# A change to a kernel

A Trainium2 kernel in Tile. Each change is traced through the code before it is run; then its result is given, and at the end why.

## The inputs

From the reference program:

~~~python
D_MODEL = 1024
BATCH = 1
SEQ = 512
DEPTH = 2
GRID_W = 64
CTX_LEN = 256
N_MIXERS = 4
HEAD_DIM = 64
GQA_HEADS = 16
GQA_KV_HEADS = 4
CONV_WIDTH = 31
DIFF_HEADS = 8
DIFF_V_DIM = 2 * HEAD_DIM
SWA_HEADS = 16
SWA_KV_HEADS = 4
WINDOW = 128
Q_BLOCK = 128
D_FF = 4 * D_MODEL
ROPE_THETA = 10000.0
EPS = 1e-6
NEG_INF = -1e30
kernel_name = 'hybrid_interleaved_dit_prefix_trunk'
_drawn_inputs = setup_inputs
def setup_inputs(seed: int = 0) -> dict:
    key = jax.random.key(seed)
    ks = iter(jax.random.split(key, 48))
    D = D_MODEL
    def nrm(shape, scale):
        return jax.random.normal(next(ks), shape, jnp.float32) * scale
    def gain(shape):
        return 1.0 + nrm(shape, 0.02)
    nA, nB, nC, nD = (_n_layers_of(m) for m in range(N_MIXERS))
    gqa_w = (GQA_HEADS + 2 * GQA_KV_HEADS) * HEAD_DIM
    swa_w = (SWA_HEADS + 2 * SWA_KV_HEADS) * HEAD_DIM
    return {
        'x': nrm((BATCH, SEQ, D), 1.0),
        'c': nrm((BATCH, D), 1.0),
        'ctx': nrm((BATCH, CTX_LEN, D), 1.0),
        'c_ctx': nrm((D,), 1.0),
        'norm1_g': gain((DEPTH, D)),
        'norm2_g': gain((DEPTH, D)),
        'mod_w': nrm((DEPTH, D, 6 * D), 0.5 * D ** -0.5),
        'mod_b': nrm((DEPTH, 6 * D), 0.02),
        'mlp_up': nrm((DEPTH, D, D_FF), D ** -0.5),
        'mlp_down': nrm((DEPTH, D_FF, D), D_FF ** -0.5),
        'gqa_w_qkv': nrm((nA, D, gqa_w), D ** -0.5),
        'gqa_q_g': gain((nA, HEAD_DIM)),
        'gqa_k_g': gain((nA, HEAD_DIM)),
        'gqa_w_o': nrm((nA, GQA_HEADS * HEAD_DIM, D), (GQA_HEADS * HEAD_DIM) ** -0.5),
        'conv_w_pw1': nrm((nB, D, 2 * D), D ** -0.5),
        'conv_b_pw1': nrm((nB, 2 * D), 0.02),
        'conv_w_dw': nrm((nB, CONV_WIDTH, D), CONV_WIDTH ** -0.5),
        'conv_b_dw': nrm((nB, D), 0.02),
        'conv_ln_g': gain((nB, D)),
        'conv_ln_b': nrm((nB, D), 0.02),
        'conv_w_pw2': nrm((nB, D, D), D ** -0.5),
        'conv_b_pw2': nrm((nB, D), 0.02),
        'diff_w_qkv': nrm((nC, D, 3 * DIFF_HEADS * DIFF_V_DIM), D ** -0.5),
        'diff_q_g': gain((nC, HEAD_DIM)),
        'diff_k_g': gain((nC, HEAD_DIM)),
        'diff_lam_q1': nrm((nC, HEAD_DIM), 0.1),
        'diff_lam_k1': nrm((nC, HEAD_DIM), 0.1),
        'diff_lam_q2': nrm((nC, HEAD_DIM), 0.1),
        'diff_lam_k2': nrm((nC, HEAD_DIM), 0.1),
        'diff_subln_g': gain((nC, DIFF_V_DIM)),
        'diff_w_o': nrm((nC, DIFF_HEADS * DIFF_V_DIM, D), (DIFF_HEADS * DIFF_V_DIM) ** -0.5),
        'swa_w_qkv': nrm((nD, D, swa_w), D ** -0.5),
        'swa_q_g': gain((nD, HEAD_DIM)),
        'swa_k_g': gain((nD, HEAD_DIM)),
        'swa_sink': nrm((nD, SWA_HEADS), 0.5),
        'swa_w_o': nrm((nD, SWA_HEADS * HEAD_DIM, D), (SWA_HEADS * HEAD_DIM) ** -0.5),
    }
def setup_inputs(seed=0):
    import zlib
    import numpy as np
    out = dict(_drawn_inputs(seed))
    spreads = {}
    factors = {'ctx': 5.129,
     'norm1_g': 8.0,
     'norm2_g': 4.345,
     'gqa_q_g': 8.0,
     'gqa_k_g': 8.0,
     'conv_b_pw1': 64.0,
     'conv_b_dw': 64.0,
     'conv_ln_g': 64.0,
     'conv_ln_b': 64.0,
     'conv_b_pw2': 64.0}
    for name, (base, spread) in spreads.items():
        noise = np.random.default_rng([zlib.crc32(name.encode()), seed]).standard_normal(out[name].shape)
        drawn = base * np.exp(spread * noise) if base else spread * noise
        out[name] = jnp.asarray(drawn.astype(out[name].dtype))
    for name, factor in factors.items():
        out[name] = (out[name] * factor).astype(out[name].dtype)
    return out
~~~

## The kernel

This version passes the check below. Parts that the changes do not touch are left out, as marked.

~~~python
from contextlib import ExitStack
import numpy as np
import concourse.bass as bass
import concourse.tile as tile
from concourse import mybir
from concourse._compat import with_exitstack
F32 = mybir.dt.float32
F32R = mybir.dt.float32r
AF = mybir.ActivationFunctionType
ALU = mybir.AluOpType
AX = mybir.AxisListType
PSUM = bass.MemoryType.PSUM
P = 128
D = 1024
NT = D // P
SEQ = 512
CTX = 256
DFF = 4096
HD = 64
NH = 16
NKV = 4
NKEY = CTX + SEQ
NKT = NKEY // P
TAPS = 31
PAD = TAPS // 2
EPS = 1e-6
NPH = 4
NGRP = D * NPH // P
NBLK = 7
SHUF = 2
OFFJ = 6
LASTD = 3
KVCUT = [2, 3, 4]
NU = 16
SPLIT = (3,)
POOLW = (11, 12, 13, 43, 44, 56)
WOT = ((4, 4, 0), (0, 0, 0))
FULL = [t for t in range(NKT) if t not in SPLIT]
B0 = 1
SHORT = (0, 1, 2, 4)
def taps_of(blocks):
    return [(NPH * sh + d + PAD, d, sh) for sh in range(-4, 5) for d in range(1 - NPH, NPH)
            if sh + 4 in blocks and 0 <= NPH * sh + d + PAD < TAPS]
ENDS = taps_of([0, 8])
ALL_ENDS = ENDS + taps_of([B0])
PAR = [("cc", 16), ("sel", 2), ("mask", 2), ("b01", 16), ("modb", 96), ("n1g", 16), ("n2g", 16), ("bpw1", 16), ("bdw", 8), ("lng", 8), ("lnb", 8), ("bpw2", 8), ("wend", NT * len(ALL_ENDS))]
POFF = {}
# ... lines 48 to 51 left out
NPAR = _o
HS = [slice(0, 256), slice(256, 512)]
CST = [("ident", P), ("cos", 4 * 32), ("sin", 4 * 32), ("qg", HD), ("kg", HD), ("i32", 32)]
COFF = {}
# ... lines 56 to 59 left out
NCST = _o
@with_exitstack
def trunk(ctx: ExitStack, tc: tile.TileContext, par, cst, xT, cT, modp, modt, wqkv, wo, up, down, pw1, wtoe, pw2, out):
    nc = tc.nc
    pers = ctx.enter_context(tc.tile_pool(name="pers", bufs=1))
    wraw = ctx.enter_context(tc.tile_pool(name="wraw", bufs=2))
    whl = ctx.enter_context(tc.tile_pool(name="whl", bufs=4))
    sm = ctx.enter_context(tc.tile_pool(name="sm", bufs=4))
    tp = ctx.enter_context(tc.tile_pool(name="tp", bufs=1))
    def tmp(n=512, dt=F32):
        return tp.tile([P, n], dt, tag="t", name="t", bufs=6)
    ps = ctx.enter_context(tc.tile_pool(name="ps", bufs=1, space=PSUM))
    rr = [0]
    def mm_bank():
        i = rr[0] % 5
        rr[0] += 1
        if i < 3:
            return ps.tile([P, 512], F32, tag="mm", name="mm", bufs=3)
        return ps.tile([P, 512], F32, tag="pv", name="pv", bufs=2)
    def sn_bank():
        return ps.tile([P, 512], F32, tag="sn", name="sn", bufs=3)
    def ms_bank():
        return ps.tile([P, 512], F32, tag="sn", name="sn", bufs=3)
    par_t = pers.tile([P, NPAR], F32, name="par_t")
    nc.sync.dma_start(par_t, par)
    def pcol(name, i=0, n=1):
        o, _ = POFF[name]
        return par_t[:, o + i:o + i + n]
    cst_t = pers.tile([P, NCST], F32, name="cst_t")
    ident = cst_t[:, 0:P]
    sel = pcol("sel", 0, 2)[0:4]
    ones = pers.tile([P, P], F32, name="ones")
    nc.vector.memset(ones, 1.0)
    inv_d = pers.tile([P, P], F32, name="inv_d")
    nc.vector.memset(inv_d, 1.0 / D)
    ones_r = pers.tile([P, P], F32R, name="ones_r")
    nc.scalar.copy(ones_r, ones)
    def act_set(name):
        tc.keep_in_program_order(nc.scalar.preload_act_table_set(name))
    act_set("natural_log_exp_and_others")
    sil = pers.tile([P, NT, 2], F32, name="sil")
    sil4 = pers.tile([P, NT * 4 + 96], F32R, name="sil4")
# ... lines 102 to 111 left out
    spare = [pers.tile([P, SEQ], F32, tag=f"{n}{j}", name="m2") for j in range(4, NT) for n in ("hh", "hl")]
    extra = [None, 0]
    def split_parts(raw, pos):
# ... lines 115 to 118 left out
        def part(i, eng=nc.gpsimd if pos in POOLW else nc.vector):
            hi = pool.tile([P, 1024], F32R, tag="whi", name="whi", bufs=4)
            lo = pool.tile([P, 1024], F32R, tag="wlo", name="wlo", bufs=4)
            r = raw[:, i * 1024:(i + 1) * 1024]
            nc.scalar.copy(hi, r)
            eng.tensor_tensor(out=lo, in0=r, in1=hi.bitcast(F32), op=ALU.subtract)
            res.append((hi, lo))
        def at(o, n):
            hi, lo = res[o // 1024]
            o %= 1024
            return hi[:, o:o + n], lo[:, o:o + n]
        return lambda *e: part(0, *e), lambda *e: part(1, *e), at
    def split(raw, pos):
        first, second, at = split_parts(raw, pos)
        first()
        second()
        return at
# ... lines 136 to 141 left out
    def mlp_order():
        seq = [("u", 0), ("u", 1)]
        for g in range(8):
            seq.append(("d", g))
            if g + 2 < 8:
                seq.append(("u", g + 2))
        return seq
    mlp_end = []
    def mlp_w(l):
        for kind, g in mlp_order():
            for i in range(2):
                wlist.append(up[l, 2 * g + i] if kind == "u" else down[l, g, i])
        mlp_end.append(len(wlist))
    mlp_w(0)
# ... lines 156 to 162 left out
    def w_load():
        raw = wraw.tile([P, 2048], F32, tag="raw", name="raw")
        nc.sync.dma_start(raw, wlist[wpos[0]])
        wpos[0] += 1
        return raw, wpos[0] - 1
    def w_fetch():
        if wpos[0] < len(wlist):
            wready.append(split(*w_load()))
    def w_next(ahead=1):
        while len(wready) < 1 + ahead and wpos[0] < len(wlist):
            w_fetch()
        return wready.pop(0)
    def w_prefetch(n):
        while len(wready) < n and wpos[0] < len(wlist):
            w_fetch()
    def rsqrt_small(v, n):
        s = sm.tile([P, 8], F32, tag="s1", name="s1")
        nc.scalar.activation(s[:, :n], v, AF.Ln)
        r0 = sm.tile([P, 8], F32, tag="s2", name="s2")
        nc.scalar.activation(r0[:, :n], s[:, :n], AF.Exp, scale=-0.5)
        t = sm.tile([P, 8], F32, tag="s3", name="s3")
        nc.vector.tensor_tensor(out=t[:, :n], in0=r0[:, :n], in1=r0[:, :n], op=ALU.mult)
        nc.vector.scalar_tensor_tensor(out=t[:, :n], in0=t[:, :n], scalar=-0.5, in1=v, op0=ALU.mult, op1=ALU.mult)
        r = sm.tile([P, 8], F32, tag="s4", name="s4")
        nc.vector.scalar_tensor_tensor(out=r[:, :n], in0=t[:, :n], scalar=1.5, in1=r0[:, :n], op0=ALU.add, op1=ALU.mult)
        return r
    def rstd_bcast(sqs, st, rb):
# ... lines 190 to 195 left out
        v = sm.tile([P, 8], F32, tag="s0", name="s0")
# ... lines 197 to 204 left out
    class SqAcc:
        def __init__(self, eng):
            self.t = [None, None]
            self.eng = eng
        def add(self, src, hf):
            s = tmp(256)
            nc.scalar.activation(s, src, AF.Square)
            if self.t[hf] is None:
                self.t[hf] = pers.tile([P, 256], F32, tag="sqa", name="sqa", bufs=4)
                self.eng.tensor_copy(self.t[hf], s)
            else:
                self.eng.tensor_tensor(out=self.t[hf], in0=self.t[hf], in1=s, op=ALU.add)
    def norm_half(sq, hf, A, B):
        if hf == 0:
            norm_half.sn = [sn_bank(), sn_bank()]
        rb = norm_half.sn[hf][:, 0:256]
        rstd_bcast([sq.t[hf]], norm_half.sn[hf][:, 256:258], rb)
        for j in range(NT):
            modulate(x[j][:, HS[hf]], rb, A(j), B(j), hh[j][:, HS[hf]], hl[j][:, HS[hf]], 256)
    def pair_gemm(evac, after, ticks=(0, 0, 0)):
# ... lines 225 to 240 left out
    def modulate(src, rb, A, B, hi, lo, n):
        t = tmp()
        nc.vector.scalar_tensor_tensor(out=t[:, :n], in0=src, scalar=A, in1=rb[:, :n], op0=ALU.mult, op1=ALU.mult)
        nc.scalar.activation(hi, t[:, :n], AF.Identity, bias=B)
        nc.vector.scalar_tensor_tensor(out=lo, in0=t[:, :n], scalar=B, in1=hi.bitcast(F32), op0=ALU.add, op1=ALU.subtract)
    def passes(acc, ahi, alo, bhi, blo, first, last):
        nc.tensor.matmul(acc, lhsT=ahi, rhs=bhi, start=first, stop=False)
        nc.tensor.matmul(acc, lhsT=ahi, rhs=blo, start=False, stop=False)
        nc.tensor.matmul(acc, lhsT=alo, rhs=bhi, start=False, stop=last)
    mcol = pers.tile([P, 12, NT], F32, name="mcol")
    gcol = pers.tile([P, 12, NT], F32, name="gcol")
    modi = {}
    sbc = pers.tile([P, D], F32, name="sbc")
    def mod_slot(l, v):
        return l * 6 + v
    mod_raw = []
    def mod_fetch():
        if len(mod_raw) + mod_pos[0] < len(mod_units):
            idx, b, i = mod_units[mod_pos[0] + len(mod_raw)]
            raw = wraw.tile([P, 1024], F32, tag="mraw", name="mraw", bufs=2)
            nc.sync.dma_start(raw, modt[idx, b, :, i * 1024:(i + 1) * 1024])
            mod_raw.append(raw)
    def mod_unit(raw, idx, b, i, pool):
        l, v = MODV[idx]
        s = mod_slot(l, v)
        if pool is not None:
            n = 1024
            nc.gpsimd.tensor_tensor(out=raw, in0=raw, in1=sbc, op=ALU.mult)
            while n > 32:
                n //= 2
                nc.gpsimd.tensor_tensor(out=raw[:, :n], in0=raw[:, :n], in1=raw[:, n:2 * n], op=ALU.add)
            o = idx * 128 + (2 * b + i) * 16
            nc.gpsimd.tensor_tensor(out=pool[:, o:o + 16], in0=raw[:, :16], in1=raw[:, 16:32], op=ALU.add)
            return
        part = sm.tile([P, 4], F32, tag="mp", name="mp")
# ... lines 276 to 283 left out
    def mod_final(l, v):
        s = mod_slot(l, v)
        mb = pcol("modb", l * 48 + v * 8, 8)
        nc.vector.tensor_tensor(out=mcol[:, s], in0=mcol[:, s], in1=mb, op=ALU.add)
        if v in (1, 4):
            g = pcol("n1g" if v == 1 else "n2g", l * 8, 8)
            nc.vector.scalar_tensor_tensor(out=gcol[:, s], in0=mcol[:, s], scalar=1.0, in1=g, op0=ALU.add, op1=ALU.mult)
    MODV = [(0, 2), (0, 3), (0, 4), (0, 5)] + [(1, v) for v in range(6)]
    mod_units = [(i, b, h) for i in range(10) for b in range(4) for h in range(2)]
    mod_pos = [0]
    def mod_run(k, pool=None):
        for _ in range(k):
            if mod_pos[0] < len(mod_units):
                while len(mod_raw) < 2 and len(mod_raw) + mod_pos[0] < len(mod_units):
                    mod_fetch()
                u = mod_units[mod_pos[0]]
                mod_pos[0] += 1
                mod_unit(mod_raw.pop(0), *u, pool)
                mod_fetch()
    def col(l, v, j):
        return mcol[:, mod_slot(l, v), j:j + 1]
    def acol(l, v, j):
        return gcol[:, mod_slot(l, v), j:j + 1]
    def relu2(mp, at, key, acc):
        r = tmp()
        nc.scalar.activation(r, acc, AF.Relu)
        ah = mp.tile([P, SEQ], F32R, tag="ah", name="ah", bufs=10)
        al = mp.tile([P, SEQ], F32R, tag="al", name="al", bufs=10)
        nc.scalar.activation(ah, r, AF.Square)
        a = tmp()
        nc.vector.tensor_tensor(out=a, in0=acc, in1=r, op=ALU.mult)
        nc.vector.tensor_tensor(out=al, in0=a, in1=ah.bitcast(F32), op=ALU.subtract)
        at[key] = (ah, al)
    def mlp(l, after):
        final = after is None
        sq = SqAcc(nc.vector)
        with tc.tile_pool(name=f"mlp{l}", bufs=1) as mp:
            at = {}
            extra[0], extra[1] = mp, mlp_end[l]
            for kind, g in mlp_order():
# ... lines 324 to 338 left out
                elif g < 7 or final:
                    for i in range(2):
                        w = w_next()
                        for m in range(4):
                            if m % 2 and l == 0:
                                mod_run(1)
                            j = i * 4 + m
                            parts = [slice(0, SEQ)]
                            if g == 7 and j == NT - 1:
                                parts = HS
                            for hs in parts:
                                acc = mm_bank()
                                for k in range(4):
# ... lines 352 to 355 left out
                                if g == 7:
                                    nc.sync.dma_start(out[:, j, hs], x[j][:, hs])
                else:
                    ws = [w_next(1), w_next(1)]
                    w_prefetch(2)
# ... lines 361 to 372 left out
    with ExitStack() as st0:
        ap = st0.enter_context(tc.tile_pool(name="ap", bufs=1))
        def mod_load(b, v, dst):
            res = []
            o = 0
            for t in dst:
                n = t.shape[1]
                nc.sync.dma_start(t, modp[b * 2 + v][:, o:o + n])
                res += [t[:, q:q + 512] for q in range(0, n, 512)]
                o += n
            return res
        def q4_pair():
            return [ap.tile([P, 1024], F32, tag="q4", name="mraw0", bufs=4) for _ in range(2)]
        mvq = {}
        def mod_prep(b, v, qs):
            for q in qs:
                raw = mraw0[b][v][q]
                hi = ap.tile([P, 512], F32R, tag="u", name="mhi", bufs=NU)
                lo = ap.tile([P, 512], F32R, tag="u", name="mlo", bufs=NU)
                nc.scalar.copy(hi, raw)
                eng = nc.vector if q % 2 or (b, v, q) == (0, 1, 2) else nc.gpsimd
                last = eng.tensor_tensor(out=lo, in0=raw, in1=hi.bitcast(F32), op=ALU.subtract)
                if eng is nc.gpsimd:
                    mvq["pool"] = last
                mvq[b, v, q] = hi, lo
        def mod_mv(b, v, qs):
            pr = mrow(b, v)[0:96]
            for q in qs:
                for e in range(2):
                    k = 2 * q + e
                    for i, w in enumerate(mvq[b, v, q]):
                        nc.tensor.matmul(pr, lhsT=sil4[:, 4 * k:4 * k + 96], rhs=w[:, e * 256:(e + 1) * 256],
                                         start=k == 0 and i == 0, stop=k == NT - 1 and i == 1)
        ab = pers.tile([P, 4, 2, 2, 2], F32, name="ab")
        kv_acc = [mm_bank() for _ in range(3)]
        def pv_bank():
            return ps.tile([P, 512], F32, tag="pv", name="pv", bufs=2)
        rbc = pv_bank()
        kv_acc.append(pv_bank())
        rr[0] = 5
        rbx = sn_bank()
        col_bank = sn_bank()
        row_bank = ms_bank()
        eps_t = pers.tile([P, 1], F32, name="eps_t")
        nc.vector.memset(eps_t, EPS)
        sh4 = pers.tile([P, 4 * 4 + 96], F32R, name="sh4")
        nc.gpsimd.memset(sh4[:, 16:].bitcast(F32), 0.0)
        def mrow(b, v):
            if v == 0 and b % 2:
                return col_bank[:, 256:512]
            return row_bank[:, v * 256:(v + 1) * 256]
        def mod_fin(b, v):
            rw = tmp()[0:4, 0:256]
            nc.scalar.copy(rw, mrow(b, v)[0:4])
            o = 8 + 8 * b + 4 * v
            for i in range(2):
                nc.tensor.matmul(col_bank[:, o + 2 * i:o + 2 * i + 2], lhsT=rw[:, i * P:(i + 1) * P], rhs=sel,
                                 start=True, stop=True)
            nc.vector.tensor_tensor(out=ab[:, b, v], in0=col_bank[:, o:o + 4].rearrange("p (i c) -> p i c", c=2),
                                    in1=pcol("b01", 4 * b + 2 * v, 2).unsqueeze(2).to_broadcast([P, 2, 2]), op=ALU.add)
            if v == 0:
                nc.vector.scalar_tensor_tensor(out=ab[:, b, 0], in0=ab[:, b, 0], scalar=1.0,
                                               in1=pcol("n1g", 2 * b, 2).unsqueeze(2).to_broadcast([P, 2, 2]),
                                               op0=ALU.add, op1=ALU.mult)
            else:
                nc.vector.tensor_scalar(out=ab[:, b, 1], in0=ab[:, b, 1], scalar1=-0.5, scalar2=None, op0=ALU.mult)
        def wide_rinv(acc, n, r):
            s = tmp()[:, :n]
            nc.scalar.activation(s, acc, AF.Ln, bias=eps_t)
            nc.scalar.activation(r, s, AF.Exp, scale=-0.5)
            t = tmp()[:, :n]
            nc.vector.tensor_tensor(out=t, in0=r, in1=r, op=ALU.mult)
            nc.vector.scalar_tensor_tensor(out=t, in0=acc, scalar=EPS, in1=t, op0=ALU.add, op1=ALU.mult)
            nc.vector.scalar_tensor_tensor(out=r, in0=t, scalar=-3.0, in1=r, op0=ALU.add, op1=ALU.mult)
            nc.vector.scalar_tensor_tensor(out=r, in0=acc, scalar=EPS, in1=r, op0=ALU.add, op1=ALU.mult)
        cx, cx2, x0 = [], [], []
        def load_c(i):
            t = ap.tile([P, 2 * CTX], F32, tag="u", name="cx", bufs=NU)
            nc.sync.dma_start(t, cT[:, i * 2 * CTX:(i + 1) * 2 * CTX])
            cx2.append(t)
            cx.extend([t[:, 0:CTX], t[:, CTX:2 * CTX]])
        def load_x(j):
            t = ap.tile([P, SEQ], F32, tag="kk", name="x0", bufs=8)
            nc.sync.dma_start(t, xT[:, j])
            x0.append(t)
        mraw0 = [[None, None] for _ in range(4)]
        raw0 = wraw.tile([P, 2048], F32, tag="raw", name="raw")
        early = [whl.tile([P, 1024], F32, tag=tag, name="m1", bufs=4) for tag in ("whi", "wlo")]
# ... lines 461 to 474 left out
        mraw0[0][1] = mod_load(0, 1, [wraw.tile([P, 1024], F32, tag="mraw", name="mraw", bufs=2) for _ in range(2)])
# ... lines 476 to 479 left out
        rbc_s = ap.tile([P, CTX], F32, name="rbc_s")
        rbx_s = ap.tile([P, SEQ], F32, tag="vt", name="rbx_s")
# ... lines 482 to 486 left out
        def targets(b, kinds="cx"):
            work = []
            for j in (2 * b, 2 * b + 1):
                if hh[j] is None:
                    hh[j] = pers.tile([P, SEQ], F32R, tag=f"hh{j}", name=f"hh{j}")
                    hl[j] = pers.tile([P, SEQ], F32R, tag=f"hl{j}", name=f"hl{j}")
                if "c" in kinds:
                    h = ap.tile([P, 2, CTX], F32R, tag="u", name="hc", bufs=NU)
                    hc[j] = h
                    work.append((cx[j], rbc_s, CTX, h[:, 0], h[:, 1], ab[:, b, 0, j % 2, 1:2], ab[:, b, 1, j % 2, 1:2]))
                work.append((x0[j], rbx_s, SEQ, hh[j], hl[j], ab[:, b, 0, j % 2, 0:1], ab[:, b, 1, j % 2, 0:1]))
            return sorted(work, key=lambda w: w[2])
        def scaled(b):
            for src, rb, n, hi, lo, A, B in targets(b):
                nc.scalar.activation(hi, src, AF.Identity, scale=A)
                nc.vector.scalar_tensor_tensor(out=lo, in0=src, scalar=A, in1=hi.bitcast(F32), op0=ALU.mult, op1=ALU.subtract)
        def shifted(b, kinds="cx"):
            work = targets(b, kinds)
            ts_ = []
            for src, rb, n, hi, lo, A, B in work:
                t = tmp()
                nc.scalar.activation(t[:, :n], src, AF.Identity, scale=A)
                ts_.append(t)
            for t, (src, rb, n, hi, lo, A, B) in zip(ts_, work):
                nc.vector.scalar_tensor_tensor(out=t[:, :n], in0=rb, scalar=B, in1=t[:, :n], op0=ALU.mult, op1=ALU.add)
            for t, (src, rb, n, hi, lo, A, B) in zip(ts_, work):
                nc.scalar.copy(hi, t[:, :n])
            for t, (src, rb, n, hi, lo, A, B) in zip(ts_, work):
                nc.vector.tensor_tensor(out=lo, in0=t[:, :n], in1=hi.bitcast(F32), op=ALU.subtract)
        def kv_gemm(b, ts_):
            for t in ts_:
                for j in (2 * b, 2 * b + 1):
                    w1, w2 = wkv[j // 4](j % 4 * 512, 512)
                    if t < 2:
                        a, c = hc[j][:, 0, t * P:(t + 1) * P], hc[j][:, 1, t * P:(t + 1) * P]
                    else:
                        a, c = hh[j][:, (t - 2) * P:(t - 1) * P], hl[j][:, (t - 2) * P:(t - 1) * P]
                    nc.tensor.matmul(kv_acc[t], lhsT=a, rhs=w1, start=j == 0, stop=False)
                    nc.tensor.matmul(kv_acc[t], lhsT=a, rhs=w2, start=False, stop=False)
                    nc.tensor.matmul(kv_acc[t], lhsT=c, rhs=w1, start=False, stop=False)
        tots = {}
        def squares(src, name):
            for s_ in src:
                if s_ is src[0]:
                    tots[name] = ap.tile([P, 512], F32, tag="u", name="tot", bufs=NU)
                    nc.scalar.activation(tots[name], s_, AF.Square)
                else:
                    sq = tmp()
                    nc.scalar.activation(sq, s_, AF.Square)
                    eng = nc.gpsimd if name == "c" else nc.vector
                    eng.tensor_tensor(out=tots[name], in0=tots[name], in1=sq, op=ALU.add)
                yield
        sqg = {"c": squares(cx2, "c"), "x": squares(x0, "x")}
        def sq_run(name, n):
            for _ in range(n):
                next(sqg[name], None)
        def stats():
            tot = tots["c"]
            for e in range(2):
                nc.tensor.matmul(rbc[:, :CTX], lhsT=inv_d, rhs=tot[:, e * CTX:(e + 1) * CTX], start=e == 0, stop=e == 1)
            nc.scalar.copy(mc, rbc[:, :CTX])
            tot = tots["x"]
            nc.tensor.matmul(rbx, lhsT=inv_d, rhs=tot, start=True, stop=True)
            nc.scalar.copy(mx, rbx)
        def stat_mms():
            tot = tots["c"]
            for t in range(2):
                for e in range(2):
                    nc.tensor.matmul(col_bank[:, t:t + 1], lhsT=tot[:, e * CTX + t * P:e * CTX + (t + 1) * P],
                                     rhs=inv_d[:, 0:1], start=e == 0, stop=e == 1)
            tot = tots["x"]
            for t in range(4):
                nc.tensor.matmul(col_bank[:, t + 2:t + 3], lhsT=tot[:, t * P:(t + 1) * P], rhs=inv_d[:, 0:1],
                                 start=True, stop=True)
        rcol = pers.tile([P, 8], F32, name="rcol")
        ecol = pers.tile([P, 8], F32, name="ecol")
        mc, mx = tmp(CTX), tmp()
        def stat_cols():
            v = sm.tile([P, 8], F32, tag="s0", name="s0")
            nc.vector.tensor_scalar(out=v[:, :NKT], in0=col_bank[:, 0:NKT], scalar1=EPS, scalar2=None, op0=ALU.add)
            nc.vector.tensor_scalar(out=ecol[:, :NKT], in0=v[:, :NKT], scalar1=EPS, scalar2=None, op0=ALU.mult)
            r = rsqrt_small(v[:, :NKT], NKT)
            nc.vector.tensor_copy(rcol[:, :NKT], r[:, :NKT])
        def sh_cols(b):
            s = sh4[:, 8 * b:8 * b + 8].rearrange("p (i q) -> p i q", q=4)
            nc.vector.tensor_copy(s[:, :, 0:2], ab[:, b, 1])
            nc.vector.tensor_tensor(out=s[:, :, 2:4], in0=ab[:, b, 1], in1=s[:, :, 0:2].bitcast(F32), op=ALU.subtract)
        def rinv_rows(rb, n, c):
            m = pcol("mask", c)
            l = ap.tile([P, 512], F32R, tag="u", name="lr", bufs=NU)
            nc.scalar.activation(l[0:68, :n], rb[0:68], AF.Identity, scale=m[0:68])
            nc.vector.scalar_tensor_tensor(out=l[64:68, :n], in0=rb[64:68], scalar=m[64:68],
                                           in1=l[64:68, :n].bitcast(F32), op0=ALU.mult, op1=ALU.subtract)
            return [l[0:68, t * P:(t + 1) * P] for t in range(n // P)]
        def shift_mm():
            for j in range(4):
                for i, w in enumerate(wkv[0](j * 512, 512)):
                    nc.tensor.matmul(row_bank[0:96], lhsT=sh4[:, 4 * j:4 * j + 96], rhs=w,
                                     start=j == 0 and i == 0, stop=j == 3 and i == 1)
        def shift_rows():
            s_r = ap.tile([P, 512], F32R, tag="u", name="sr", bufs=NU)
            nc.gpsimd.memset(s_r.bitcast(F32), 0.0)
            nc.scalar.copy(s_r[0:4], row_bank[0:4])
            nc.scalar.copy(s_r[64:68], row_bank[0:4])
            nc.vector.tensor_tensor(out=s_r[32:36], in0=row_bank[0:4], in1=s_r[0:4].bitcast(F32), op=ALU.subtract)
            return s_r
        ET = mybir.EngineType
        with tc.manual_schedule(engines={ET.PE, ET.Activation, ET.DVE, ET.Pool}):
            parts = split_parts(raw0, 0)
            wkv.append(parts[2])
            mod_prep(0, 0, range(4))
            mod_mv(0, 0, range(4))
            parts[0](nc.vector)
            mod_fin(0, 0)
            sq_run("c", 1)
            sq_run("x", 1)
            scaled(0)
            mod_prep(1, 0, range(4))
            kv_gemm(0, range(2))
            mod_mv(1, 0, range(4))
            kv_gemm(0, range(2, 3))
            sq_run("x", 1)
            parts[1](nc.gpsimd)
            mod_fin(1, 0)
            sq_run("c", 1)
            sq_run("x", 1)
            scaled(1)
            kv_gemm(0, range(3, 4))
            kv_gemm(1, range(4))
            sq_run("x", 1)
            sq_run("c", 1)
            sq_run("x", 2)
            sq_run("c", 1)
            sq_run("x", 2)
            mod_prep(2, 0, range(4))
            stats()
            mod_prep(2, 1, range(4))
            kv_acc.append(pv_bank())
            kv_acc.append(sn_bank())
            wide_rinv(mx, SEQ, rbx_s)
            wide_rinv(mc, CTX, rbc_s)
            parts = split_parts(*raw1)
            wkv.append(parts[2])
            parts[0](nc.gpsimd)
            kv_gemm(0, range(4, 5))
            mod_mv(2, 0, range(4))
            kv_gemm(0, range(5, 6))
            mod_fin(2, 0)
            mod_mv(2, 1, range(4))
            kv_gemm(1, range(4, 5))
            mod_fin(2, 1)
            kv_gemm(1, range(5, 6))
            shifted(2)
            mod_prep(0, 1, range(4))
            kv_gemm(2, range(2))
            mod_prep(1, 1, range(4))
            mod_mv(0, 1, range(4))
            kv_gemm(2, range(2, 3))
            mod_fin(0, 1)
            sh_cols(0)
            shifted(0, "x")
            mod_prep(3, 0, range(4))
            mod_mv(1, 1, range(4))
            kv_gemm(2, range(3, 4))
            mod_fin(1, 1)
            sh_cols(1)
            mod_prep(3, 1, range(4))
            mod_mv(3, 0, range(4))
            stat_mms()
            kv_gemm(2, range(4, 5))
            mod_fin(3, 0)
            shifted(1, "x")
            parts[1](nc.gpsimd)
            mod_mv(3, 1, range(4))
            kv_gemm(2, range(5, 6))
            mod_fin(3, 1)
            shift_mm()
            shifted(3)
            s_r = shift_rows()
            l_r = rinv_rows(rbc_s, CTX, 1) + rinv_rows(rbx_s, SEQ, 0)
            for i in range(2):
                dg = tmp()
                nc.vector.tensor_tensor(out=dg.rearrange("p (k q) -> p k q", k=4), in0=ident.unsqueeze(1).to_broadcast([P, 4, P]),
                                        in1=sil[:, 4 * i:4 * i + 4, 0:1].to_broadcast([P, 4, P]), op=ALU.mult)
                sb = sn_bank()
                nc.tensor.matmul(sb, lhsT=ones, rhs=dg, start=True, stop=True)
                nc.scalar.copy(sbc[:, i * 512:(i + 1) * 512], sb)
            kv_gemm(3, range(3))
            stat_cols()
            for t in range(NKT):
                if t == 3:
                    kv_gemm(3, range(3, NKT))
                nc.tensor.matmul(kv_acc[t], lhsT=l_r[t], rhs=s_r[0:68], start=False, stop=True)
        tq = ap.tile([P, 4, 2, HD], F32, name="tq")
        tk = ap.tile([P, 4, 2, HD], F32, name="tk")
        for t_, gname in ((tk, "kg"), (tq, "qg")):
            go = COFF[gname][0]
            for ci, cn in enumerate(("cos", "sin")):
                co = COFF[cn][0]
                for hf in range(2):
                    with tc.issue_after(mvq["pool"].ins):
                        nc.gpsimd.tensor_tensor(
                            out=t_[:, :, ci, hf * 32:(hf + 1) * 32],
                            in0=cst_t[:, co:co + 128].rearrange("p (t d) -> p t d", t=4),
# ... lines 691 to 693 left out
        def vview(t):
            return t.rearrange("p t (a b d) -> p t a b d", a=2, b=3)
        vt = ap.tile([P, len(FULL), 6 * HD], F32, tag="vt", name="vt")
        nc.gpsimd.memset(vview(vt)[:, :, :, 1, :], 1.0)
        if SPLIT:
            vh = ap.tile([P, len(SPLIT), 6 * HD], F32R, name="vh")
            vl = ap.tile([P, len(SPLIT), 6 * HD], F32R, name="vl")
            nc.gpsimd.memset(vview(vh)[:, :, :, 1, :].bitcast(F32), 1.0)
            nc.gpsimd.memset(vview(vl)[:, :, :, 1, :].bitcast(F32), 0.0)
        knat = []
        for t in range(NKT // 2):
            kt2 = ap.tile([P, 2, NKV, HD], F32, tag="u", name="knat", bufs=NU)
            knat += [kt2[:, 0], kt2[:, 1]]
        qnat = [ap.tile([P, NH * HD], F32, tag="q4", name="qnat", bufs=4).rearrange("p (h d) -> p h d", d=HD) for t in range(4)]
        k1 = [ap.tile([P, NKEY], F32R, tag="kk", name=f"k1_{i}", bufs=8) for i in range(NKV)]
        k2 = [ap.tile([P, NKEY], F32R, tag="kk", name=f"k2_{i}", bufs=8) for i in range(NKV)]
        def head_rstd(acc, nh, t):
            s = tmp()
            nc.scalar.activation(s[:, :nh * HD], acc[:, :nh * HD], AF.Square)
            ss = sm.tile([P, 8], F32, tag="s0", name="s0")
            nc.vector.tensor_reduce(out=ss[:, :nh], in_=s[:, :nh * HD].rearrange("p (h d) -> p h d", d=HD),
                                    op=ALU.add, axis=AX.X)
            nc.vector.tensor_scalar(out=ss[:, :nh], in0=ss[:, :nh], scalar1=1.0 / HD, scalar2=ecol[:, t:t + 1],
                                    op0=ALU.mult, op1=ALU.add)
            return rsqrt_small(ss[:, :nh], nh)
        def rope(acc, nh, tab, dst):
# ... lines 720 to 722 left out
            m = []
            for ci, (eng, src) in enumerate(((nc.vector, acc), (nc.gpsimd, raw))):
                t = raw if ci else tmp()
                tv = t[:, :n].rearrange("p (h d) -> p h d", d=HD)
                eng.tensor_tensor(out=tv, in0=src[:, :n].rearrange("p (h d) -> p h d", d=HD),
# ... lines 728 to 731 left out
        def scale_heads(dst, r, nh):
            return nc.gpsimd.tensor_tensor(out=dst, in0=dst, in1=r[:, :nh].unsqueeze(2).to_broadcast([P, nh, HD]), op=ALU.mult)
        def qkv_gemm(acc, hi_of, lo_of, ws):
            for half in range(2):
                for kk in range(4):
                    k = half * 4 + kk
                    w1, w2 = ws[half](kk * 512, 512)
                    nc.tensor.matmul(acc, lhsT=hi_of(k), rhs=w1, start=k == 0, stop=False)
                    nc.tensor.matmul(acc, lhsT=hi_of(k), rhs=w2, start=False, stop=False)
                    nc.tensor.matmul(acc, lhsT=lo_of(k), rhs=w1, start=False, stop=k == NT - 1)
        for t in range(NKT):
            acc = kv_acc[t]
            r = head_rstd(acc, NKV, t)
            if t < 2:
                nc.vector.tensor_tensor(out=knat[t], in0=acc[:, :256].rearrange("p (h d) -> p h d", d=HD),
                                        in1=kg.unsqueeze(1).to_broadcast([P, NKV, HD]), op=ALU.mult)
            else:
                rope(acc, NKV, tk[:, t - 2], knat[t])
            scale_heads(knat[t], r, NKV)
            vv = acc[:, 256:512].rearrange("p (a b d) -> p a b d", a=2, b=2)
            if t in FULL:
                nc.scalar.activation(vview(vt)[:, FULL.index(t), :, 0::2, :], vv, AF.Identity, scale=rcol[:, t:t + 1])
            else:
                for a in range(2):
                    h_, l_ = (vview(w)[:, SPLIT.index(t), a, 0::2, :] for w in (vh, vl))
# ... lines 757 to 759 left out
        def k_prep():
# ... lines 761 to 775 left out
            for kv in range(NKV):
                nc.gpsimd.memset(k2[kv][HD:HD + 2].bitcast(F32), 1.0)
        qs = {}
        nmx = {}
        dgs = {}
        qt = {}
        def q_prep(pr):
            tps = ms_bank()
            for tt in range(4):
                nc.tensor.transpose(out=tps[:, tt * P:(tt + 1) * P],
                                    in_=qnat[tt][:, 2 * pr:2 * pr + 2, :].rearrange("p h d -> p (h d)"),
                                    identity=ident)
            qt[pr] = ap.tile([P, SEQ], F32, tag="u", name="qt", bufs=NU)
            nc.scalar.copy(qt[pr], tps)
        def q_copy(pr, e):
            q1 = ap.tile([P, SEQ], F32R, tag="u", name="q1", bufs=NU)
            q2 = ap.tile([P, SEQ], F32R, tag="u", name="q2", bufs=NU)
            src = qt[pr][e * HD:(e + 1) * HD]
            nc.vector.tensor_copy(q2[0:HD], src)
            nc.scalar.copy(q1[0:HD], src)
            nc.vector.tensor_tensor(out=q1[HD:2 * HD], in0=src, in1=q2[0:HD].bitcast(F32), op=ALU.subtract)
            qs[2 * pr + e] = (q1, q2)
        def row_max(h, tt):
            q1, _ = qs[h]
            kv = h // 4
            if tt == 0:
                nmx[h] = sm.tile([P, 4, 2], F32, tag="nm", name="nm")
            for b in range(2):
                sn = sn_bank()
                nc.tensor.matmul(sn[:, :384], lhsT=q1[:, tt * P:(tt + 1) * P], rhs=k1[kv][:, b * 384:(b + 1) * 384],
                                 start=True, stop=True)
                nc.vector.tensor_reduce(out=nmx[h][:, tt, b:b + 1], in_=sn[:, :384], op=ALU.max, axis=AX.X)
        def max_diag(h):
            nm = sm.tile([P, 4], F32, tag="nn", name="nn")
            nc.vector.tensor_reduce(out=nm, in_=nmx.pop(h), op=ALU.max, axis=AX.X, negate=True)
            dg = tmp(512, F32R)
            nc.vector.tensor_tensor(
                out=dg.rearrange("p (t q) -> p t q", t=4), in0=ident.unsqueeze(1).to_broadcast([P, 4, P]),
                in1=nm.unsqueeze(2).to_broadcast([P, 4, P]), op=ALU.mult)
            return dg
        def max_row(h, dg):
            mb = ms_bank()
            nc.tensor.matmul(mb, lhsT=ones_r, rhs=dg, start=True, stop=True)
            nc.scalar.copy(qs[h][1][HD:HD + 1], mb[HD:HD + 1])
# ... lines 820 to 838 left out
        def scores(h, t):
            q1, q2 = qs[h]
            kv = h // 4
            s = ps.tile([P, 512], F32, tag="mm", name="mm", bufs=3)
            nc.tensor.matmul(s, lhsT=k1[kv][:, t * P:(t + 1) * P], rhs=q1, start=True, stop=False)
            nc.tensor.matmul(s, lhsT=k2[kv][0:HD + 1, t * P:(t + 1) * P], rhs=q2[0:HD + 1], start=False, stop=True)
            p_ = ap.tile([P, SEQ], F32, tag="u", name="pp", bufs=NU)
# ... lines 846 to 848 left out
            hl_ = whl.tile([P, 1024], F32R, tag="whi" if SPLIT.index(t) % 2 else "wlo", name="phl")
            nc.scalar.activation(hl_[:, 0:512], s, AF.Exp, scale=1.0 / 8.0)
            return p_, hl_
        def split_p(p_, hl_):
            if hl_ is not None:
                nc.vector.tensor_tensor(out=hl_[:, 512:1024], in0=p_, in1=hl_[:, 0:512].bitcast(F32), op=ALU.subtract)
        def weigh(h, t, pv, p_, hl_):
            kv = h // 4
            i = (kv // 2 * 3 + kv % 2) * HD
            if hl_ is None:
                f = FULL.index(t)
                nc.tensor.matmul(pv, lhsT=vt[:, f, i:i + P], rhs=p_, start=t == 0, stop=t == NKT - 1)
            else:
                f = SPLIT.index(t)
                passes(pv, vh[:, f, i:i + P], vl[:, f, i:i + P], hl_[:, 0:512], hl_[:, 512:1024], t == 0, t == NKT - 1)
        opair = {}
        tasks = {}
        def later(g, fn):
            tasks.setdefault(g, []).append(fn)
        def finish(g, h, pv):
            qs.pop(h)
            e = h % 2
            if e == 0:
                opair[0] = [ap.tile([P, SEQ], F32, tag="u", name=n, bufs=NU) for n in ("dn", "ou")]
# ... lines 873 to 877 left out
            if e == 1:
                j = h // 2
                rd = ap.tile([P, SEQ], F32, tag="u", name="rd", bufs=NU)
                def recip():
                    nc.scalar.activation(rd, dn, AF.Ln)
                    nc.scalar.activation(rd, rd, AF.Exp, scale=-1.0)
                def newton():
                    nc.vector.tensor_tensor(out=dn, in0=dn, in1=rd, op=ALU.mult)
                    nc.vector.scalar_tensor_tensor(out=rd, in0=dn, scalar=-2.0, in1=rd, op0=ALU.add, op1=ALU.mult)
                def scale():
                    nc.vector.scalar_tensor_tensor(out=ou, in0=ou, scalar=-1.0, in1=rd, op0=ALU.mult, op1=ALU.mult)
                def hi():
                    nc.scalar.copy(hh[j], ou)
                def lo():
                    fin[0] = nc.vector.tensor_tensor(out=hl[j], in0=ou, in1=hh[j].bitcast(F32), op=ALU.subtract)
                last = h == NH - 1
                for k, fn in enumerate((recip, newton, scale, hi, lo)):
                    later(g if last else g + 1 + k, fn)
        fin = [None]
        mparts = tmp(384)
        pend = {}
        pvs = {}
        with tc.manual_schedule(engines={mybir.EngineType.PE, mybir.EngineType.Activation, mybir.EngineType.DVE}):
            for g in range(NH * NKT + 3):
                h, t = divmod(g, NKT)
                if h < NH:
                    if t == 0:
                        pvs[h] = ps.tile([P, 512], F32, tag="pv", name="pv", bufs=2)
# ... lines 906 to 926 left out
                if t == 2 and h < NH:
                    with tc.issue_after(last_scale.ins):
                        mod_run(2 if h % 4 == 0 and h < 12 else 1 if h < 13 else 0, mparts)
                if g == NH * NKT - 12:
                    w_prefetch(1)
# ... lines 932 to 938 left out
    def proj_residual(l, v, after):
        sq = SqAcc(nc.vector)
        for half in range(2):
            def evac(i, hf, acc):
                j = half * 4 + i
                hs = HS[hf]
                nc.vector.scalar_tensor_tensor(out=x[j][:, hs], in0=acc, scalar=col(l, v, j), in1=x[j][:, hs],
                                               op0=ALU.mult, op1=ALU.add)
                sq.add(x[j][:, hs], hf)
            pair_gemm(evac, (lambda hf: after(sq, hf)) if half else None, WOT[half] if l == 0 else (0, 0, 0))
    def norm_mlp(l):
        return lambda sq, hf: norm_half(sq, hf, lambda j: acol(l, 4, j), lambda j: col(l, 3, j))
    def norm_conv(sq, hf):
        norm_half(sq, hf, lambda j: acol(1, 1, j), lambda j: col(1, 0, j))
    xp = ctx.enter_context(tc.tile_pool(name="xp", bufs=1))
    x = [xp.tile([P, SEQ], F32, name=f"x{j}") for j in range(NT)]
# ... lines 955 to 959 left out
    with ExitStack() as st1:
        cp = st1.enter_context(tc.tile_pool(name="cp", bufs=1))
        act_set("sigmoid_and_others")
        gb = sm.tile([P, 8], F32, tag="gb", name="gb", bufs=1)
        nc.vector.tensor_tensor(out=gb, in0=mcol[:, mod_slot(1, 2)], in1=pcol("bpw2", 0, 8), op=ALU.mult)
        wt = cp.tile([P, NGRP, NBLK * NPH], F32, name="wt")
# ... lines 966 to 968 left out
        zsum = cp.tile([P, SEQ], F32, name="zsum")
        cb = cp.tile([P, SEQ], F32, name="cb")
        qs = cp.tile([P, SEQ], F32, name="qs")
        ds_ = cp.tile([P, SEQ], F32, name="ds_")
        inv_h = cp.tile([P, P], F32, name="inv_h")
        nc.gpsimd.memset(inv_h, 2.0 / D)
        i32 = cst_t[:, COFF["i32"][0]:COFF["i32"][0] + 32]
        def end_taps(j, dst):
            src = ugs[j].rearrange("p (s i) -> p s i", s=NPH)
            dst = dst.rearrange("p (s i) -> p s i", s=NPH)
            for n, (k, d, sh) in enumerate(ALL_ENDS if j in SHORT else ENDS):
                so = slice(max(0, -d), NPH - max(0, d))
                si = slice(so.start + d, so.stop + d)
                io = slice(max(0, -sh), P - max(0, sh))
                ii = slice(io.start + sh, io.stop + sh)
                nc.vector.scalar_tensor_tensor(out=dst[:, so, io], in0=src[:, si, ii], scalar=pcol("wend", j * len(ALL_ENDS) + n),
                                               in1=dst[:, so, io], op0=ALU.mult, op1=ALU.add)
        def conv(j):
            u = us[j]
            cv = ps.tile([P, 512], F32, tag="pv", name="pv", bufs=2)
# ... lines 989 to 992 left out
            zj = cp.tile([P, SEQ], F32, name=f"z{j}")
            off = None
            if j >= OFFJ:
                off = cp.tile([P, SEQ], F32, tag="off", name="off", bufs=2)
                nc.vector.tensor_scalar(out=off, in0=cb, scalar1=-1.0, scalar2=None, op0=ALU.mult)
                end_taps(j, off)
            for gq in range(4):
                tz = cp.tile([P, NBLK, P], F32, tag="tz", name="tz", bufs=5)
                b0 = 1 if j in SHORT else 0
                nc.vector.tensor_tensor(
                    out=tz[:, b0:].rearrange("p b (s c) -> p (b s) c", s=NPH),
# ... lines 1004 to 1009 left out
            for s in range(NPH):
                for gq in range(4):
                    ch = slice(gq * 32, (gq + 1) * 32)
                    dst, src = zj[ch, s * P:(s + 1) * P], cvs[gq][s * 32:(s + 1) * 32, gq * P:(gq + 1) * P]
                    if last and gq < LASTD:
                        nc.vector.scalar_tensor_tensor(out=dst, in0=src, scalar=pcol("bdw", j)[ch],
                                                       in1=off[ch, s * P:(s + 1) * P], op0=ALU.add, op1=ALU.add)
                    else:
                        nc.scalar.activation(dst, src, AF.Identity, bias=pcol("bdw", j)[ch])
                if last and s % 2:
# ... lines 1020 to 1022 left out
            if j < 4:
                if j == 0:
                    nc.gpsimd.tensor_copy(zsum, zj)
                else:
                    nc.gpsimd.tensor_tensor(out=zsum, in0=zsum, in1=zj, op=ALU.add)
                if j == 3:
                    m = ms_bank()
# ... lines 1030 to 1036 left out
        def center(j, hf, off=None):
            hs = HS[hf]
            if off is None:
                nc.vector.tensor_tensor(out=z[j][:, hs], in0=z[j][:, hs], in1=cb[:, hs], op=ALU.subtract)
            else:
                ch = slice(LASTD * 32 if j == NT - 1 else 0, P)
                nc.vector.tensor_tensor(out=z[j][ch, hs], in0=z[j][ch, hs], in1=off[ch, hs], op=ALU.add)
            s = tmp(256)
            nc.scalar.activation(s, z[j][:, hs], AF.Square)
            if j == 0:
                nc.vector.tensor_copy(qs[:, hs], s)
                nc.vector.tensor_copy(ds_[:, hs], z[j][:, hs])
            else:
                nc.vector.tensor_tensor(out=ds_[:, hs], in0=ds_[:, hs], in1=z[j][:, hs], op=ALU.add)
                nc.vector.tensor_tensor(out=qs[:, hs], in0=qs[:, hs], in1=s, op=ALU.add)
        for j in range(NT):
            if j == 0:
                accs4 = pair_gemm(None, None)
            if j < 2:
                accs = accs4[2 * j:2 * j + 2]
            else:
                w = w_next()
                accs = [mm_bank() for _ in range(2)]
# ... lines 1060 to 1064 left out
            u = cp.tile([P, 4, P + 8], F32, tag="u", name="u", bufs=3)
            nc.gpsimd.memset(u[:, :, 0:4], 0.0)
            nc.gpsimd.memset(u[:, :, P + 4:], 0.0)
            ug = cp.tile([P, SEQ], F32, tag="ug", name="ug", bufs=3)
            nc.vector.scalar_tensor_tensor(out=ug, in0=accs[0], scalar=pcol("bpw1", j), in1=sg, op0=ALU.add, op1=ALU.mult)
            ugs.append(ug)
            for gq in range(4):
                for s in range(NPH):
                    dst, src = u[s * 32:(s + 1) * 32, gq, 4:P + 4], ug[gq * 32:(gq + 1) * 32, s * P:(s + 1) * P]
                    if gq < SHUF:
                        nc.scalar.copy(dst, src)
                    else:
                        nc.gpsimd.tensor_copy(dst, src)
            us.append(u)
# ... lines 1079 to 1085 left out
        for hf in range(2):
# ... lines 1087 to 1091 left out
            var = cp.tile([P, 256], F32, name=f"var{hf}")
            nc.vector.scalar_tensor_tensor(out=var, in0=eq[:, hs], scalar=EPS, in1=m2, op0=ALU.add, op1=ALU.subtract)
            r0 = cp.tile([P, 256], F32, name=f"r0_{hf}")
# ... lines 1095 to 1116 left out
def _layout(inp):
    f = np.float32
    a = {k: np.asarray(v) for k, v in inp.items()}
    def cols(v):
        return np.ascontiguousarray(v.reshape(-1, P).T)
    par = np.zeros((P, NPAR), f)
    def put(name, v):
        o, w = POFF[name]
        par[:, o:o + w] = v
# ... lines 1126 to 1140 left out
    par[:4, POFF["sel"][0]:POFF["sel"][0] + 2] = np.tile(np.eye(2, dtype=f), (2, 1))
    for o in (0, 32, 64):
        par[o:o + 4, POFF["mask"][0]:POFF["mask"][0] + 2] = np.tile(np.eye(2, dtype=f), (2, 1))
    rows = SEQ // 64
    row = np.repeat(np.arange(rows, dtype=f), 64)
    col = np.tile(np.arange(64, dtype=f), rows)
# ... lines 1147 to 1154 left out
    def fm(v):
        return np.ascontiguousarray(v.T.reshape(NT, P, -1).transpose(1, 0, 2))
    def ktile(w, n):
        kt = w.shape[0] // P
        return w.reshape(kt, P, -1, n).transpose(2, 1, 0, 3).reshape(-1, P, kt * n)
# ... lines 1160 to 1172 left out
    cst[:, COFF["i32"][0]:] = np.tile(np.eye(32, dtype=f), (NPH, 1))
# ... lines 1174 to 1190 left out
_ORDER = ["par", "cst", "xT", "cT", "modp", "modt", "wqkv", "wo", "up", "down", "pw1", "wtoe", "pw2"]
def kernel(**inputs):
# ... lines 1193 to 1197 left out
    for name in _ORDER:
        v = lay[name]
        arrays[f"in_{name}_dram"] = v
        args.append(nc.dram_tensor(f"in_{name}_dram", v.shape, mybir.dt.from_np(v.dtype), kind="ExternalInput").ap())
    args.append(nc.dram_tensor("out_0_dram", (P, NT, SEQ), F32, kind="ExternalOutput").ap())
# ... lines 1203 to 1208 left out
~~~

## The check

Each version is built for the chip and then run in the instruction-level simulator with its race detector on. The run must end, and the outputs must be finite and agree with the reference within bounds. A version can fail by a data race, a semaphore race, a deadlock, NaN or inf, wrong values, a read of memory that it has not written, or a refusal by the build. The simulator fills memory that was never written with NaN and refuses most reads of bytes that still belong to an earlier tile. Tile gives a tile its slot at its first write; tiles of one tag take their slots in the order in which the code first writes them, while other ready work may be reordered; a deadlock over slots is found when the kernel is built. The race detector takes semaphore waits and drains, with what follows from them, as order. Queue order serves between TensorE's matmuls and transposes, except in the row-tile case below; on another engine it does not order a compute instruction's write after an earlier compute instruction's read, whatever the distance. It also counts as data races, when nothing orders them, two engines on one PSUM bank and 32-partition quadrant, reads included; two matmuls from different row tiles of one tiling mode into one bank and quadrant; and two Pool instructions in which different Q7 cores both read or both write the same 16 partitions, the cores being counted from each operand's start partition. A wait on an engine's compute instruction covers its earlier compute instructions. Most reads of SBUF or PSUM bytes last written under another tensor's name are refused, padding included.

## Change 1, to the kernel above

~~~diff
--- before.py
+++ after.py
@@ -420,7 +420,8 @@
         def mrow(b, v):
             if v == 0 and b % 2:
                 return col_bank[:, 256:512]
-            return row_bank[:, v * 256:(v + 1) * 256]
+            o = 0 if (b, v) == (3, 1) else v * 256
+            return row_bank[:, o:o + 256]
         def mod_fin(b, v):
             rw = tmp()[0:4, 0:256]
             nc.scalar.copy(rw, mrow(b, v)[0:4])
@@ -632,38 +633,40 @@
             mod_mv(2, 0, range(4))
             kv_gemm(0, range(5, 6))
             mod_fin(2, 0)
+            mod_prep(0, 1, range(4))
             mod_mv(2, 1, range(4))
             kv_gemm(1, range(4, 5))
             mod_fin(2, 1)
             kv_gemm(1, range(5, 6))
             shifted(2)
-            mod_prep(0, 1, range(4))
+            mod_mv(0, 1, range(4))
+            mod_prep(3, 0, range(4))
             kv_gemm(2, range(2))
-            mod_prep(1, 1, range(4))
-            mod_mv(0, 1, range(4))
+            mod_prep(3, 1, range(4))
             kv_gemm(2, range(2, 3))
             mod_fin(0, 1)
             sh_cols(0)
-            shifted(0, "x")
-            mod_prep(3, 0, range(4))
+            mod_mv(3, 0, range(4))
+            kv_gemm(2, range(3, 4))
+            mod_fin(3, 0)
+            mod_prep(1, 1, range(4))
+            mod_mv(3, 1, range(4))
+            parts[1](nc.gpsimd)
+            kv_gemm(2, range(4, 5))
+            mod_fin(3, 1)
             mod_mv(1, 1, range(4))
-            kv_gemm(2, range(3, 4))
+            shifted(3)
+            kv_gemm(2, range(5, 6))
             mod_fin(1, 1)
             sh_cols(1)
-            mod_prep(3, 1, range(4))
-            mod_mv(3, 0, range(4))
+            shift_mm()
             stat_mms()
-            kv_gemm(2, range(4, 5))
-            mod_fin(3, 0)
-            shifted(1, "x")
-            parts[1](nc.gpsimd)
-            mod_mv(3, 1, range(4))
-            kv_gemm(2, range(5, 6))
-            mod_fin(3, 1)
-            shift_mm()
-            shifted(3)
+            shifted(0, "x")
             s_r = shift_rows()
             l_r = rinv_rows(rbc_s, CTX, 1) + rinv_rows(rbx_s, SEQ, 0)
+            kv_gemm(3, range(3))
+            shifted(1, "x")
+            stat_cols()
             for i in range(2):
                 dg = tmp()
                 nc.vector.tensor_tensor(out=dg.rearrange("p (k q) -> p k q", k=4), in0=ident.unsqueeze(1).to_broadcast([P, 4, P]),
@@ -671,8 +674,6 @@
                 sb = sn_bank()
                 nc.tensor.matmul(sb, lhsT=ones, rhs=dg, start=True, stop=True)
                 nc.scalar.copy(sbc[:, i * 512:(i + 1) * 512], sb)
-            kv_gemm(3, range(3))
-            stat_cols()
             for t in range(NKT):
                 if t == 3:
                     kv_gemm(3, range(3, NKT))
~~~

### Trace

1. Hunks in order.
 - `mrow`: (3,1) moves from `row_bank[:, 256:512]` to columns 0:256; other units keep their places.
 - Main hunk: `mod_prep(0,1)` moves ahead of `mod_mv(2,1)`. Both b=3 preps move ahead of `mod_fin(0,1)`. `mod_prep(1,1)`, its `mod_mv` and `mod_fin` move later. `shift_mm`, `stat_mms`, `shifted(0,"x")`, `shifted(1,"x")`, `kv_gemm(3, range(3))` and `stat_cols` are reordered. Tag "u" (16 slots), tag "t" (6 slots), `row_bank` and `col_bank` are touched.
 - Last hunk: removes the old places of `kv_gemm(3, range(3))` and `stat_cols`.

2. Does the new `mrow` slice overwrite a live row? Columns 0:256 last held (2,0), read by `nc.scalar.copy(rw, mrow(b, v)[0:4])` in `mod_fin(2,0)`, before `mod_mv(3,1)`. `mod_mv(1,1)` uses 256:512 after (3,1)'s group has stopped. Its start clears bits across the bank, but not data (Trainium skill, PSUM page). `shift_mm` follows `mod_fin(1,1)`. The groups do not interleave; closed.

3. Are the shift operands ready? `sh_cols(0)` and `sh_cols(1)` both precede `shift_mm`, so sh4 columns 0:16 are written; columns 16: come from the memset. `shift_rows` follows `shift_mm`. Closed.

4. Are the scaled hh tiles overwritten early? `kv_gemm(0, range(5, 6))` and `kv_gemm(1, range(5, 6))` precede `shifted(0,"x")` and `shifted(1,"x")`. Both `mod_fin(b,1)` precede them too. Closed. `stat_cols` still follows `stat_mms`.

5. Does tag "u" still fit, given `bufs=NU` = 16 and the fixed order of PE, Activation, DVE and Pool in `manual_schedule`? Each `mod_prep` of four quarters first-writes 8 tiles (hi, lo), released only by the matching `mod_mv` on PE. Long-lived tiles: four cx tiles, each until its scaled/shifted block, and the two totals until `stat_mms`.

6. First trips, unchanged: 4 cx + 8 = 12 at prep(0,0). With two totals and two hc tiles, less cx 0, the count is 7; prep(1,0) makes 15. After `kv_gemm(1, range(4))` the live tiles are cx 2, cx 3 and the two totals: 4. Prep(2,0) makes 12. Prep(2,1) needs 20 and stalls for `mod_mv(2,0)`; PE reaches that through `stats` and `kv_gemm(0, range(4, 5))`, whose ACT inputs precede the stall. Closed.

7. Middle trip, new prep(0,1): 4 + 8 of (2,1) + 8 = 20. The last four tiles wait for `mod_mv(2,1)`. In front of it on PE stand `mod_fin(2,0)`'s matmuls, whose `rw` copy is ahead of prep(0,1) on ACT. This one resolves.

8. `shifted(2)` takes two hc tiles and ends cx 2. `mod_mv(0,1)` then frees its 8, leaving cx 3, two totals, two hc: 5. Prep(3,0) makes 13. `kv_gemm(2, range(2))` releases the hc pair: 11.

9. Prep(3,1) now needs 8 with 5 free. hi0, lo0, hi1, lo1, hi2 fit; lo2 on Pool and hi3 on ACT (`nc.scalar.copy(hi, raw)`) do not. What can free a slot?
 - cx 3: `shifted(3)`, later on ACT.
 - totals: `stat_mms`, later on PE.
 - (3,0) tiles: only `mod_mv(3,0)`.
 PE order before that is `kv_gemm(2, range(2, 3))`, then `mod_fin(0,1)`'s matmuls, which read `rw`. The write of `rw`, `nc.scalar.copy(rw, mrow(b, v)[0:4])`, stands after all of prep(3,1) on ACT.

10. The cycle: ACT's hi3 copy waits for a slot; the slot waits for `mod_mv(3,0)`; that is behind `mod_fin(0,1)`'s matmul on PE; the matmul waits for ACT's `rw` copy; that copy is behind hi3. No engine in it may reorder.

11. Does the same count condemn the old order, which would make it suspect? Old prep(1,1) also reached 19, but `mod_mv(0,1)` followed `kv_gemm(2, range(2))` directly. Old prep(3,0) followed `mod_fin(0,1)` on ACT, and old prep(3,1) followed `mod_fin(1,1)`, so each needed `rw` was already written. The count agrees with the passing code.

12. Remaining places: new prep(1,1) waits for `mod_mv(3,1)`, with `mod_fin(3,0)`'s copy already ahead of it; no cycle there. Tag "t": `shifted(3)` holds four, within six. The left-out raw loads (which tiles feed the q4 slots) cannot be checked, and the finding does not need them.

13. One fault stands, independent of timing: 3 + 8 + 8 = 19 tiles against 16 slots, with the release behind a PE instruction that needs the blocked ACT queue. It is met when slots are assigned, before any run. The forecast is a slot deadlock found at build.

Verdict before the run: it deadlocks (chance of passing: 5 in 100).

### Result

The version deadlocked.

~~~text
DeadlockException: Deadlock detected!
Tile raw_1041 (needed by I-1042, InstDMACopy from kernel.py::165) is waiting for a slot of tag 'raw' (without tag= or offset=, a tile's tag is its name) of pool 'wraw' (bufs=2); all of that tag's slots are held by raw_1031, raw_164.
Tile vt_881 (needed by I-882, InstMemset from kernel.py::698) is waiting for a slot of tag 'vt' (without tag= or offset=, a tile's tag is its name) of pool 'ap' (bufs=1); all of that tag's slots are held by rbx_s_182.
Tile mraw_1615 (needed by I-1616, InstDMACopy from kernel.py::261) is waiting for a slot of tag 'mraw' (without tag= or offset=, a tile's tag is its name) of pool 'wraw' (bufs=2); all of that tag's slots are held by mraw_1604, mraw_1606.
Tile mlo_605 (needed by I-607, InstTensorTensor from kernel.py::394) is waiting for a slot of tag 'u' of pool 'ap' (bufs=16); all of that tag's slots are held by cx_150, mhi_568, mhi_572, mhi_576, mhi_580, mhi_596, mhi_600, mhi_604, mlo_569, mlo_573, mlo_577, mlo_581, mlo_597, mlo_601, tot_231, tot_233.
If the tiles on a line above must be live at the same time, raise bufs= for their tag or give some of them another tag.
  line 1204, in kernel: with tile.TileContext(nc) as tc:
~~~

## Trying a fix

Steps 9 and 10 found it: `mlo_605` is lo2 of (3,1). The 16 holders are `cx_150`, `tot_231`, `tot_233`, (3,0)'s eight from `mhi_568` to `mlo_581`, and (3,1)'s five, `mhi_596` to `mlo_601` plus `mhi_604`. `mod_fin(0, 1)` must precede that prep.

~~~diff
--- before.py
+++ after.py
@@ -643,7 +643,7 @@
             mod_prep(3, 0, range(4))
             kv_gemm(2, range(2))
+            mod_fin(0, 1)
             mod_prep(3, 1, range(4))
             kv_gemm(2, range(2, 3))
-            mod_fin(0, 1)
             sh_cols(0)
             mod_mv(3, 0, range(4))
~~~

The `rw` copy and the `ab` add now precede the stalled prep, so PE can reach `mod_mv(3, 0)`, which frees eight slots. Later, prep (1,1) counts 3 + 8 + 8 = 19, but `mod_mv(3, 1)` needs only copies already ahead; `shifted(3)` then reaches 13. Tag "t" stays within six. The left-out raw loads remain a risk, though no such load is listed as waiting. A pass is likely. Chance of passing: 87 in 100.

The patched version passed the check.

The pass confirms the forecast; no chip ran it. The patch cures the fault, giving up `kv_gemm(2, range(2, 3))` as work ahead of `mod_fin(0, 1)`'s matmuls on PE. "must precede" is too strong: by the printed order, moving `mod_mv(3, 0, range(4))` ahead of those matmuls would likely serve, untested. "needs only copies" is false: `mod_mv(3, 1, range(4))` also reads `lo` tiles that DVE and Pool write, already ahead too. "no such load is listed as waiting" cannot stand as written: the message lists two loads as waiting, for `raw_1041` in `w_load` and for `mraw_1615` in `mod_fetch`.

## Why change 1 failed

The rule comes from the code: tag "u" has `bufs=NU` slots, and `tc.manual_schedule` keeps each listed engine in written order. A prep may need more slots than are free only if the PE instruction that releases them can be reached without work queued behind that prep. The original kernel also reached 19, protected because each `rw` copy needed came before the prep that had to wait.

On a chip. The build stops while the instructions are being ordered, so no program exists and nothing reaches a chip.

On a chip. The build stops while the instructions are being ordered, so no program exists and nothing reaches a chip.

The trace in hindsight. The trace's forecast was right. Steps 8 to 10 decided it, and step 11's recount of the old order holds. Step 12 left the raw loads open because their lines are left out. The message shows raw and mraw waits too, but it does not say whether they are independent; the patched version passes without touching a load, which suggests that they are not. Step 12's claim that the new `mod_prep(1, 1, range(4))` closes no cycle fits the patched version, where that prep still follows `mod_fin(3, 0)` and still precedes `mod_mv(3, 1, range(4))`.

To carry over. When blocks are reordered inside a manual schedule, count the live tiles of each shared tag at every first write. Where the count exceeds `bufs`, follow the releasing instruction back through its inputs and everything queued before it, and check that none of it needs an instruction queued behind the blocked first write.
